# A change to a kernel

A Trainium2 kernel in Tile. Each change is traced through the code before it is run; then its result is given, and at the end why.

## The inputs

From the reference program:

~~~python
D_MODEL = 1024
BATCH = 1
SEQ = 1024
DEPTH = 1
HEAD_DIM = 64
D_MIX = D_MODEL
D_SSM = D_MIX // 4
D_ATTN = D_MIX // 2
D_CONV = D_MIX - D_SSM - D_ATTN
SSM_GROUP = 16
N_SSM_GROUPS = D_SSM // SSM_GROUP
SSM_STATE = 64
DT_MIN = 1e-3
DT_MAX = 1e-1
N_ATTN_HEADS = D_ATTN // HEAD_DIM
Q_BLOCK = 128
CONV_WIDTH = 3
N_CONV_HEADS = D_CONV // HEAD_DIM
N_OUT_HEADS = D_MIX // HEAD_DIM
D_IN = D_SSM + 3 * D_ATTN + N_ATTN_HEADS + 3 * D_CONV
N_EXPERTS = 16
N_GROUPS = 4
EXPERTS_PER_GROUP = N_EXPERTS // N_GROUPS
TOP_K = 2
D_EXPERT = D_MODEL // 2
EPS = 1e-6
kernel_name = "hymba_s5_fox_shortconv_grouped_moe"
~~~

The reference program's inputs, by name, type and shape:

~~~text
x: float32 [1, 1024, 1024]
c: float32 [1, 1024]
ada_w: float32 [1, 1024, 6144]
ada_b: float32 [1, 6144]
norm1_g: float32 [1, 1024]
w_in: float32 [1, 1024, 2568]
forget_b: float32 [1, 8]
lam_re: float32 [1, 16, 64]
lam_im: float32 [1, 16, 64]
log_dt: float32 [1, 16]
ssm_b_re: float32 [1, 16, 64, 16]
ssm_b_im: float32 [1, 16, 64, 16]
ssm_c_re: float32 [1, 16, 16, 64]
ssm_c_im: float32 [1, 16, 16, 64]
ssm_d: float32 [1, 256]
glu_w: float32 [1, 256, 256]
glu_b: float32 [1, 256]
q_norm_g: float32 [1, 64]
k_norm_g: float32 [1, 64]
conv_w: float32 [1, 3, 256]
out_norm_g: float32 [1, 1024]
w_out: float32 [1, 1024, 1024]
norm2_g: float32 [1, 1024]
w_router: float32 [1024, 16]
router_bias: float32 [16]
w_gate: float32 [1, 16, 1024, 512]
w_up: float32 [1, 16, 1024, 512]
w_down: float32 [1, 16, 512, 1024]
~~~

## The kernel

This version passes the check below. Parts that the changes do not touch are left out, as marked.

~~~python
import math
from contextlib import ExitStack
import concourse.bass as bass
import concourse.tile as tile
from concourse import mybir
from concourse._compat import with_exitstack
F32 = mybir.dt.float32
F32R = mybir.dt.float32r
BF16 = mybir.dt.bfloat16
I32 = mybir.dt.int32
AF = mybir.ActivationFunctionType
ALU = mybir.AluOpType
AX = mybir.AxisListType
PSUM = bass.MemoryType.PSUM
DRAM = bass.MemoryType.DRAM
P = 128
S = 1024
D = 1024
NT = S // P
KD = D // P
EPS = 1e-6
NH = 8
HD = 64
NE = 16
DE = 512
MAGIC = 12582912.0
RAW = 5
def ap_of(t, off, dims):
    return bass.AP(tensor=t.tensor, offset=t.offset + off, ap=[list(d) for d in dims])
def block_kernel(tc, I, out, dbg=None, upto="all"):
    nc = tc.nc
    V, A, G, T = nc.vector, nc.scalar, nc.gpsimd, nc.tensor
    dump = dbg if dbg is not None else (lambda name, ap: None)
    stack = ExitStack()
    with stack:
        _emit(tc, nc, V, A, G, T, I, out, dump, upto, stack)
def _emit(tc, nc, V, A, G, T, I, out, dump, upto, stack):
    enter = stack.enter_context
    cp = enter(tc.tile_pool(name="cp", bufs=1, side="left"))
    dp = enter(tc.tile_pool(name="dp", bufs=1, space=DRAM))
    def new_stack():
        es = ExitStack()
        stack.callback(es.close)
        return es
    def tt(o, a, b, op, eng=None):
        (eng or V).tensor_tensor(o, a, b, op=op)
    def rsqrt(pool, a, tag):
        shp = list(a.shape)
        i = pool.tile(shp, I32, name=tag + "_i", tag=tag + "_i")
        y = pool.tile(shp, F32, name=tag + "_y", tag=tag + "_y")
        t = pool.tile(shp, F32, name=tag + "_t", tag=tag + "_t")
        V.tensor_scalar(i, a.bitcast(I32), 1, None, op0=ALU.logical_shift_right)
        V.tensor_scalar(y[:].bitcast(I32), i, -1.0, float(0x5F3759DF), op0=ALU.mult, op1=ALU.add)
        for _ in range(3):
            V.scalar_tensor_tensor(t, y, -0.5, y, op0=ALU.mult, op1=ALU.mult)
            V.tensor_tensor(t, t, a, op=ALU.mult)
            V.scalar_tensor_tensor(y, t, 1.5, y, op0=ALU.add, op1=ALU.mult)
        return y
    def rms_scale(pool, ss, n, tag):
        m = pool.tile(list(ss.shape), F32, name=tag + "_m", tag=tag + "_m")
        V.tensor_scalar(m, ss, 1.0 / n, EPS, op0=ALU.mult, op1=ALU.add)
        return rsqrt(pool, m[:], tag)
    identF = cp.tile([P, P], F32, name="identF")
    G.memset(identF, 0.0)
    G.affine_select(out=identF, in_=identF, compare_op=ALU.not_equal, fill=1.0, base=0,
                    pattern=[[-1, P]], channel_multiplier=1)
    identR = cp.tile([P, P], F32R, name="identR")
    V.tensor_copy(identR, identF)
    identB = cp.tile([P, P], BF16, name="identB")
    V.tensor_copy(identB, identF)
    onesF = cp.tile([P, P], F32, name="onesF")
    V.memset(onesF, 1.0)
    triF = cp.tile([P, P], F32, name="triF")
    G.affine_select(out=triF, in_=onesF, compare_op=ALU.is_ge, fill=0.0, base=0,
                    pattern=[[1, P]], channel_multiplier=-1)
    triS = cp.tile([P, P], F32, name="triS")
    tt(triS, triF, identF, ALU.subtract)
    maskF = cp.tile([P, P], F32, name="maskF")
    G.memset(maskF, 0.0)
    G.affine_select(out=maskF, in_=maskF, compare_op=ALU.is_ge, fill=-1.0e30, base=0,
                    pattern=[[-1, P]], channel_multiplier=1)
    maskB = cp.tile([P, P], BF16, name="maskB")
    V.tensor_copy(maskB, maskF)
    blkF = cp.tile([P, P], F32, name="blkF")
    V.memset(blkF, 0.0)
    V.memset(blkF[0:64, 0:64], 1.0)
    V.memset(blkF[64:128, 64:128], 1.0)
    NPV = 48 + 8 + 8 + 8 + 6
    pv = cp.tile([P, NPV], F32, name="pv")
    prow = cp.tile([P, P], F32, name="prow")
    V.memset(prow, 0.0)
    r0 = 0
    for nm, n in (("ada_b", 48), ("norm1_g", 8), ("norm2_g", 8), ("out_norm_g", 8)):
        nc.sync.dma_start(out=prow[r0:r0 + n, :], in_=I[nm].rearrange("(r c) -> r c", c=P))
        r0 += n
    nc.sync.dma_start(out=prow[r0:r0 + 6, :], in_=I["conv_w"].rearrange("w (r c) -> (w r) c", c=P))
    adabT, n1T, n2T, ogT, cwT = pv[:, 0:48], pv[:, 48:56], pv[:, 56:64], pv[:, 64:72], pv[:, 72:78]
    c_act = cp.tile([P, 8], F32, name="c_act")
    c_in = cp.tile([P, 8], F32, name="c_in")
    nc.sync.dma_start(out=c_in, in_=I["c"].rearrange("o (p t) -> (o p) t", t=8))
    A.activation(c_act, c_in, AF.Silu)
    s1T = cp.tile([P, 8], F32, name="s1T")
    b1T = cp.tile([P, 8], F32, name="b1T")
    adaw = I["ada_w"].rearrange("(p t) n -> p t n", t=8)
    es_ps1 = new_stack()
    ps_mm = es_ps1.enter_context(tc.tile_pool(name="ps_mm", bufs=3, space=PSUM))
    ps_tp = es_ps1.enter_context(tc.tile_pool(name="ps_tp", bufs=3, space=PSUM))
    ps_ms = es_ps1.enter_context(tc.tile_pool(name="ps_ms", bufs=2, space=PSUM))
    es_h = new_stack()
    hp = es_h.enter_context(tc.tile_pool(name="hp", bufs=1, side="left"))
    hTh = hp.tile([P, KD, S], F32R, name="hTh")
    hTl = hp.tile([P, KD, S], F32R, name="hTl")
    with ExitStack() as es0:
        xp = es0.enter_context(tc.tile_pool(name="xp", bufs=4, side="left"))
        ap = es0.enter_context(tc.tile_pool(name="ap", bufs=6, side="left"))
        ac = es0.enter_context(tc.tile_pool(name="ac", bufs=1, side="left"))
        tp0 = es0.enter_context(tc.tile_pool(name="tp0", bufs=3, side="left"))
        pvp = ps_ms.tile([P, P], F32, name="pvp", tag="ms")
# ... lines 119 to 121 left out
        for half in (1, 0):
            acc = ac.tile([P, 1024], F32, name=f"acc{half}")
            accs[half] = acc
            for t in range(8):
                w = ap.tile([P, 1024], F32, name="adw", tag="adw")
                nc.sync.dma_start(out=w, in_=adaw[:, t, half * 1024:(half + 1) * 1024])
                if t == 0:
                    V.tensor_scalar(acc, w, c_act[:, 0:1], None, op0=ALU.mult)
                else:
                    V.scalar_tensor_tensor(acc, w, c_act[:, t:t + 1], acc, op0=ALU.mult, op1=ALU.add)
        sump = ps_ms.tile([P, 16], F32, name="sump", tag="ms")
# ... lines 133 to 142 left out
        for i in range(NT):
            xt = xp.tile([P, D], F32, name="xt", tag="xt")
            nc.gpsimd.dma_start(out=xt, in_=I["x"][i * P:(i + 1) * P, :])
            sq = tp0.tile([P, D], F32, name="sq", tag="sq", bufs=1)
            ss = tp0.tile([P, 1], F32, name="ss", tag="ss")
# ... lines 148 to 151 left out
            if i % 4 == 3:
                half = i // 4
                for k in range(KD):
                    pt = ps_tp.tile([P, 512], F32, name="pt", tag="tp")
                    for j in range(4):
                        T.transpose(pt[:, j * P:(j + 1) * P], xn_t[half * 4 + j][:, k * P:(k + 1) * P], identF)
                    h32 = tp0.tile([P, 512], F32, name="h32", tag="h32")
# ... lines 159 to 167 left out
    def load_split(pool, src, n, tag, kn=KD, raw_k=2, raw_bufs=3, bufs=2, scale=None):
        hi = pool.tile([P, kn, n], F32R, name=tag + "h", tag=tag + "h", bufs=bufs)
        lo = pool.tile([P, kn, n], F32R, name=tag + "l", tag=tag + "l", bufs=bufs)
        parts = src if isinstance(src, list) else [src]
        for k0 in range(0, kn, raw_k):
            raw = pool.tile([P, raw_k, n], F32, name=tag + "r", tag=tag + "r", bufs=raw_bufs)
# ... lines 174 to 178 left out
            for k in range(raw_k):
                kk = k0 + k
                if scale is None:
                    A.activation(hi[:, kk, :], raw[:, k, :], AF.Copy)
                    tt(lo[:, kk, :], raw[:, k, :], hi[:, kk, :].bitcast(F32), ALU.subtract)
                else:
                    A.activation(hi[:, kk, :], raw[:, k, :], AF.Copy, scale=scale[:, kk:kk + 1])
                    V.scalar_tensor_tensor(lo[:, kk, :], raw[:, k, :], scale[:, kk:kk + 1],
                                           hi[:, kk, :].bitcast(F32), op0=ALU.mult, op1=ALU.subtract)
        return hi, lo
    def mm3(o, sh, sl, mh, ml, kn=KD):
        for k in range(kn):
            T.matmul(o, lhsT=sh(k), rhs=mh(k), start=(k == 0), stop=False)
            T.matmul(o, lhsT=sl(k), rhs=mh(k), start=False, stop=False)
        for k in range(kn):
            T.matmul(o, lhsT=sh(k), rhs=ml(k), start=False, stop=(k == kn - 1))
    es_s5 = new_stack()
    s5 = es_s5.enter_context(tc.tile_pool(name="s5", bufs=1, side="right"))
    sm = es_s5.enter_context(tc.tile_pool(name="sm", bufs=1, side="right"))
    cnt = [0]
    def small(shape=(P, 8), dt=F32):
        cnt[0] += 1
        return sm.tile(list(shape), dt, name=f"sm{cnt[0]}")
    def ld8(nm):
        t = small()
        nc.gpsimd.dma_start(out=t, in_=ap_of(I[nm], 0, [[1, P], [P, 8]]))
        return t
# ... lines 206 to 210 left out
    def mul(a, b, shape=(P, 8)):
        o = small(shape)
        tt(o, a, b, ALU.mult)
        return o
    def rnd(x, scale):
        o = small()
        V.tensor_scalar(o, x, scale, MAGIC, op0=ALU.mult, op1=ALU.add)
        V.tensor_scalar(o, o, MAGIC, None, op0=ALU.subtract)
        return o
# ... lines 220 to 283 left out
    def cmul(o_re, o_im, ar, ai, br, bi, t1, t2, eng=None):
        tt(t1, ar, br, ALU.mult, eng)
        tt(t2, ai, bi, ALU.mult, eng)
        tt(o_re, t1, t2, ALU.subtract, eng)
        tt(t1, ar, bi, ALU.mult, eng)
        tt(t2, ai, br, ALU.mult, eng)
        tt(o_im, t1, t2, ALU.add, eng)
# ... lines 291 to 305 left out
    br_, bi_ = s5.tile([P, 8, 16], F32, name="br_"), s5.tile([P, 8, 16], F32, name="bi_")
    for t_, nm in ((br_, "ssm_b_re"), (bi_, "ssm_b_im")):
        nc.gpsimd.dma_start(out=t_, in_=ap_of(I[nm], 0, [[16, P], [2048, 8], [1, 16]]))
    bbr, bbi = s5.tile([P, 8, 16], F32, name="bbr"), s5.tile([P, 8, 16], F32, name="bbi")
# ... lines 310 to 313 left out
    ct = s5.tile([P, 2, P], F32, name="ct")
    cl = s5.tile([P, 2, P], F32, name="cl")
# ... lines 316 to 319 left out
    pc = ps_ms.tile([P, 2, P], F32, name="pc", tag="ms")
# ... lines 321 to 327 left out
    car = s5.tile([P, 8, 9, 16], F32, name="car")
    can = s5.tile([P, 8, 9, 16], F32, name="can")
    ta = s5.tile([P, 8, 9, 16], F32, name="ta", tag="ta")
    tb = s5.tile([P, 8, 9, 16], F32, name="tb", tag="tb")
# ... lines 332 to 338 left out
    wbt = s5.tile([P, 2, 8, 8, 16], F32, name="wbt", tag="wv")
# ... lines 340 to 349 left out
    wb = s5.tile([P, 2, 8, P], F32, name="wb", tag="wx")
    for n in range(2):
        for r4 in range(2):
            pt = ps_tp.tile([P, 512], F32, name="pt", tag="tp")
# ... lines 354 to 357 left out
    gk = s5.tile([16, 16, 8, 16], F32, name="gk", tag="uy")
    gkv = gk[:].rearrange("p (r t) d h -> p t r (d h)", t=2)
    for two in range(2):
        sl = slice(64 * two, 64 * two + 64)
        for r4 in range(2):
            pg = ps_ms.tile([16, 4, P], F32, name="pg", tag="ms")
# ... lines 364 to 370 left out
    dsk = s5.tile([16, 16], F32, name="dsk")
    nc.gpsimd.dma_start(out=dsk, in_=ap_of(I["ssm_d"], 0, [[1, 16], [16, 16]]))
    dsd = s5.tile([16, 16, 16], F32, name="dsd")
    tt(dsd, dsk[:, :, None].to_broadcast([16, 16, 16]), identF[:16, None, :16].to_broadcast([16, 16, 16]), ALU.mult)
    tt(gk[:, :, 0, :], gk[:, :, 0, :], dsd, ALU.add)
    kt = s5.tile([P, 16, P], F32, name="kt")
# ... lines 377 to 389 left out
    tr = s5.tile([P, 8, P], F32, name="tr")
    ti = s5.tile([P, 8, P], F32, name="ti")
    dec = s5.tile([P, 8, P], F32, name="dec")
    t1 = s5.tile([P, 8, P], F32, name="t1", tag="ta")
    t2 = s5.tile([P, 8, P], F32, name="t2", tag="tb")
# ... lines 395 to 409 left out
    wp = es_w.enter_context(tc.tile_pool(name="wp", bufs=2, side="left"))
# ... lines 411 to 413 left out
    u_tok = s5.tile([P, 16, 8, 16], F32, name="u_tok", tag="uy")
    f_sb = s5.tile([P, NH, 8], F32, name="f_sb")
    for j in range(8):
        pm = ps_mm.tile([P, 512], F32, name="pm", tag="mm")
# ... lines 418 to 422 left out
    fb = s5.tile([P, NH], F32, name="fb")
    nc.gpsimd.dma_start(out=fb, in_=ap_of(I["forget_b"], 0, [[0, P], [1, NH]]))
    cumd = dp.tile([NH, S], F32, name="cumd")
    with tc.tile_pool(name="fp", bufs=1, side="left") as fp:
        fl = fp.tile([P, NH, 8], F32, name="fl")
        tt(fl, f_sb, fb[:, :, None].to_broadcast([P, NH, 8]), ALU.add)
        na = fp.tile([P, NH, 8], F32, name="na")
        V.scalar_tensor_tensor(na, fl, -1.0, fl, op0=ALU.mult, op1=ALU.min)
        ex = fp.tile([P, NH, 8], F32, name="ex")
        A.activation(ex, na, AF.Exp)
        dn = fp.tile([P, NH, 8], F32, name="dn")
        V.tensor_scalar(dn, ex, 2.0, None, op0=ALU.add)
        V.reciprocal(dn, dn)
        sv = fp.tile([P, NH, 8], F32, name="sv")
        tt(sv, ex, dn, ALU.mult)
        s2 = fp.tile([P, NH, 8], F32, name="s2")
        tt(s2, sv, sv, ALU.mult)
        q = fp.tile([P, NH, 8], F32, name="q")
# ... lines 441 to 446 left out
        lf = fp.tile([P, NH, 8], F32, name="lf")
        V.scalar_tensor_tensor(lf, q, -2.0, fl, op0=ALU.mult, op1=ALU.add)
        d0 = fp.tile([P, NH, 8], F32, name="d0")
        V.memset(d0, 1.0)
        V.memset(d0[:, :, 0:1], 0.0)
        cu = fp.tile([P, NH, 8], F32, name="cu")
        V.tensor_tensor_scan(cu[:].rearrange("p h j -> p (h j)"), d0[:].rearrange("p h j -> p (h j)"),
                             lf[:].rearrange("p h j -> p (h j)"), 0.0, op0=ALU.mult, op1=ALU.add)
        tot = fp.tile([P, NH], F32, name="tot")
        V.tensor_copy(tot, cu[:, :, 7])
        po = ps_ms.tile([P, NH], F32, name="po", tag="ms")
        T.matmul(po, lhsT=triS, rhs=tot, start=True, stop=True)
        offs = fp.tile([P, NH], F32, name="offs")
        V.tensor_copy(offs, po)
        nq = fp.tile([P, NH, 8], F32, name="nq")
# ... lines 462 to 465 left out
    ug = s5.tile([P, 16, P], F32, name="ug")
    for r4 in range(4):
        pt = ps_tp.tile([P, 512], F32, name="pt", tag="tp")
# ... lines 469 to 471 left out
    vv = s5.tile([P, 2, 8, P], F32, name="vv", tag="wv")
    vr, vi = vv[:, 0], vv[:, 1]
    for r2 in range(4):
        px = ps_ms.tile([P, 2, 2, P], F32, name="px", tag="ms")
# ... lines 476 to 484 left out
    xx = s5.tile([P, 2, 8, P], F32, name="xx", tag="wx")
# ... lines 486 to 497 left out
    ys = s5.tile([P, 8, 256], F32, name="ys", tag="uy")
    ysv = ys[:].rearrange("p j (r t h) -> p t r j h", t=2, h=16)
    for two in range(2):
        sl = slice(64 * two, 64 * two + 64)
        for r4 in range(2):
            py = ps_ms.tile([P, 4, P], F32, name="py", tag="ms")
# ... lines 504 to 516 left out
    yd = dp.tile([S, 256], F32, name="yd")
    gluw = s5.tile([P, 2, 256], F32, name="gluw")
    nc.gpsimd.dma_start(out=gluw, in_=I["glu_w"].rearrange("(k p) n -> p k n", p=P))
    glub = s5.tile([P, 256], F32, name="glub")
    nc.gpsimd.dma_start(out=glub, in_=ap_of(I["glu_b"], 0, [[0, P], [1, 256]]))
    gt = s5.tile([P, 2, 8, P], F32, name="gt", tag="ug")
    for k in range(2):
        for j4 in range(2):
            pt = ps_tp.tile([P, 512], F32, name="pt", tag="tp")
# ... lines 526 to 528 left out
    yq = s5.tile([P, 8, 256], F32, name="yq", tag="wx")
    for j2 in range(4):
        pm = ps_ms.tile([P, 2, 256], F32, name="pgl", tag="ms")
# ... lines 532 to 539 left out
    ssy = s5.tile([P, 32], F32, name="ssy")
    V.tensor_reduce(ssy, yq[:].rearrange("p j (h d) -> p (j h) d", d=HD), axis=AX.X, op=ALU.add)
    rsy = rms_scale(s5, ssy[:], HD, "rsy")
    ysh = ys[:].rearrange("p j (h d) -> p (j h) d", d=HD)
# ... lines 544 to 546 left out
    cd = dp.tile([2, P, S], F32, name="cd")
    with tc.tile_pool(name="cv", bufs=1, side="left") as cv:
        hcs = cv.tile([P, 2, S], F32, name="hcs")
        zt = cv.tile([P, 2, S + 2], F32, name="zt")
        V.memset(zt[:, :, 0:2], 0.0)
        for nm, c0 in (("hc", 1800), ("cg", 2312), ("bg", 2056)):
            wh, wl = load_split(wp, w_in[:, :, c0:c0 + 256], 264 - 8, "w")
            for cc in range(2):
                for hf in range(2):
                    sl = slice(hf * 512, hf * 512 + 512)
                    cs_ = slice(cc * P, cc * P + P)
                    pm = ps_mm.tile([P, 512], F32, name="pm", tag="mm")
# ... lines 559 to 562 left out
                    elif nm == "cg":
                        tt(zt[:, cc, 2 + hf * 512:514 + hf * 512], pm, hcs[:, cc, sl], ALU.mult)
                    else:
                        tt(hcs[:, cc, sl], pm, hcs[:, cc, sl], ALU.mult)
                if nm == "cg":
# ... lines 568 to 573 left out
        for cc in range(2):
            for hf in range(2):
                sl = slice(hf * 512, hf * 512 + 512)
                A.activation(zt[:, cc, sl], hcs[:, cc, sl], AF.Square)
                pn = ps_mm.tile([P, 512], F32, name="pn", tag="mm")
# ... lines 579 to 589 left out
    kv = es_kv.enter_context(tc.tile_pool(name="kv", bufs=1, side="right"))
    kT = kv.tile([P, NH, S], F32R, name="kT")
    vs = kv.tile([P, NH, NT, P], F32R, name="vs")
    qd = dp.tile([S, 512], F32, name="qd")
    modd = dp.tile([1, 4096], F32, name="modd")
    with tc.tile_pool(name="pk", bufs=2, side="left") as pk:
        for b_ in range(8):
            c0 = 2048 + b_ * 512
            acc = pk.tile([P, 512], F32, name="acc2", tag="acc2", bufs=1)
            for t in range(8):
                w = pk.tile([P, 512], F32, name="adw2", tag="adw2", bufs=3)
                nc.gpsimd.dma_start(out=w, in_=adaw[:, t, c0:c0 + 512])
                if t == 0:
                    V.tensor_scalar(acc, w, c_act[:, 0:1], None, op0=ALU.mult)
                else:
                    V.scalar_tensor_tensor(acc, w, c_act[:, t:t + 1], acc, op0=ALU.mult, op1=ALU.add)
            pr = ps_ms.tile([1, 512], F32, name="pr", tag="ms")
            T.matmul(pr, lhsT=onesF[:, 0:1], rhs=acc, start=True, stop=True)
            row = pk.tile([1, 512], F32, name="row", tag="row", bufs=1)
# ... lines 609 to 611 left out
        gq = pk.tile([P, HD], F32, name="gq", bufs=1)
        gk_ = pk.tile([P, HD], F32, name="gk_", bufs=1)
# ... lines 614 to 616 left out
        def tok(i):
            return slice(i * P, (i + 1) * P)
        def project(c0, i, wh, wl):
            pm = ps_mm.tile([P, 512], F32, name="pm", tag="mm")
            mm3(pm[:, :256], lambda k: hTh[:, k, tok(i)], lambda k: hTl[:, k, tok(i)],
                lambda k: wh[:, k, :], lambda k: wl[:, k, :])
            return pm
        for which, base in (("k", 768), ("v", 1280), ("q", 256)):
            for hg in range(2):
                wh, wl = load_split(wp, w_in[:, :, base + hg * 256:base + hg * 256 + 256], 256, "w")
                for i4 in range(2):
                    if which != "v":
                        r32 = pk.tile([P, 16, HD], F32, name="r32", tag="r32")
                        sq = pk.tile([P, 16, HD], F32, name="sq", tag="sq", bufs=1)
                        ss = pk.tile([P, 16], F32, name="ss", tag="ss")
# ... lines 632 to 641 left out
                    if which == "v":
                        continue
                    V.tensor_reduce(ss, sq, axis=AX.X, op=ALU.add)
                    rs = rms_scale(pk, ss[:], HD, "rk")
                    tt(r32, r32, rs[:, :, None].to_broadcast([P, 16, HD]), ALU.mult)
# ... lines 647 to 652 left out
                    ks = pk.tile([P, 16, P], F32R, name="ks", tag="ks", bufs=1)
                    A.activation(ks[:, :, 0:HD], r32, AF.Copy)
                    tt(ks[:, :, HD:P], r32, ks[:, :, 0:HD].bitcast(F32), ALU.subtract)
                    for h in range(4):
                        pt = ps_tp.tile([P, 512], F32R, name="ptk", tag="tp")
# ... lines 658 to 669 left out
    op_ = es_o.enter_context(tc.tile_pool(name="op_", bufs=1, side="left"))
    o_all = op_.tile([P, NT, NH, HD], F32, name="o_all")
    l_all = op_.tile([P, NT, NH], F32, name="l_all")
    wo_src = I["w_out"].rearrange("(k p) n -> p k n", p=P)
    es_wo = new_stack()
    wo = es_wo.enter_context(tc.tile_pool(name="wo", bufs=1, side="left"))
    wos = [load_split(wo, wo_src[:, :, 0:512], 512, "wo0", raw_bufs=2, bufs=1, scale=ogT)]
    with ExitStack() as esa:
        pa = esa.enter_context(tc.tile_pool(name="pa", bufs=2, side="left"))
        ps_s = esa.enter_context(tc.tile_pool(name="ps_s", bufs=2, space=PSUM))
        ps_t = esa.enter_context(tc.tile_pool(name="ps_t", bufs=3, space=PSUM))
        ps_o = esa.enter_context(tc.tile_pool(name="ps_o", bufs=1, space=PSUM))
        def prep_q(qb, hg):
            q32 = pa.tile([P, 4, HD], F32, name="q32", tag="q32", bufs=3)
            nc.sync.dma_start(out=q32, in_=qd[qb * P:(qb + 1) * P, hg * 256:hg * 256 + 256].rearrange(
                "p (h d) -> p h d", d=HD))
            qs = pa.tile([P, 4, 3, HD], F32R, name="qs", tag="qs", bufs=2)
# ... lines 687 to 689 left out
            qt = pa.tile([P, 2, 4, P], F32R, name="qt", tag="qt", bufs=4)
            qf = qs[:].rearrange("p h s d -> p h (s d)")
            for n in range(2):
                pt = ps_t.tile([P, 512], F32R, name="ptq", tag="t")
                for h in range(4):
                    T.transpose(pt[:, h * P:(h + 1) * P], qf[:, h, n * HD:n * HD + P], identR)
                (A.copy if n else V.tensor_copy)(qt[:, n].rearrange("p h q -> p (h q)"), pt[:].bitcast(F32))
            return qt
        for m in range(4):
            W = 256 * (m + 1)
            for hg in range(2):
                qts = [prep_q(2 * m + b, hg) for b in range(2)]
                for h4 in range(4):
                    h = hg * 4 + h4
                    nq = pa.tile([P, S], F32, name="nqb", tag="nqb")
                    nc.sync.dma_start(out=nq[:, :W], in_=ap_of(cumd, h * S, [[0, P], [1, W]]))
                    ps = []
                    for b in range(2):
                        qb = 2 * m + b
                        w = P * (qb + 1)
                        sp = ps_s.tile([P, S], F32, name="sp", tag="s")
# ... lines 711 to 717 left out
                        lg = pa.tile([P, S], F32, name="lg", tag="lg", bufs=4)
                        mx = pa.tile([P, 1], F32, name="mx", tag="mx", bufs=4)
# ... lines 720 to 724 left out
                    po = ps_o.tile([P, 256], F32, name="po", tag="o")
                    for kp in range(m + 1):
                        last = kp == m
                        pt = ps_t.tile([P, 512], F32, name="ptp", tag="t")
                        for kb in range(2):
                            for b in range(2):
                                if last and kb == 1 and b == 0:
                                    continue
                                c0 = kb * 256 + (b * P if not (last and kb) else 0)
                                k0 = (2 * kp + kb) * P
                                T.transpose(pt[:, c0:c0 + P], ps[b][:, k0:k0 + P], identF)
                        n = 384 if last else 512
                        ph = pa.tile([P, 512], F32R, name="ph", tag="ph", bufs=3)
                        pl = pa.tile([P, 512], F32R, name="pl", tag="pl", bufs=3)
                        A.activation(ph[:, :n], pt[:, :n], AF.Copy)
                        tt(pl[:, :n], pt[:, :n], ph[:, :n].bitcast(F32), ALU.subtract)
                        for kb in range(2):
                            k = 2 * kp + kb
                            o_, r_ = (slice(P, 256), slice(256, 384)) if last and kb else (slice(0, 256), slice(kb * 256, kb * 256 + 256))
                            T.matmul(po[:, o_], lhsT=vs[:, h, k, :], rhs=ph[:, r_], start=(k == 0), stop=False)
                            T.matmul(po[:, o_], lhsT=vs[:, h, k, :], rhs=pl[:, r_], start=False, stop=bool(last and kb))
                    ot = pa.tile([P, 256], F32, name="ot", tag="ot", bufs=2)
                    A.activation(ot, po, AF.Copy)
                    pt = ps_t.tile([P, 512], F32, name="ptp", tag="t")
# ... lines 749 to 754 left out
        for m in range(2):
            sl = slice(m * 4, m * 4 + 4)
            ov = o_all[:, sl].rearrange("p i h d -> p (i h) d")
            sq = pa.tile([P, 32, HD], F32, name="sqo", tag="sqo", bufs=1)
            A.activation(sq, ov, AF.Square)
            ss = pa.tile([P, 32], F32, name="sso", tag="sso")
            V.tensor_reduce(ss, sq, axis=AX.X, op=ALU.add)
            lv = l_all[:, sl].rearrange("p i h -> p (i h)")
            l2 = pa.tile([P, 32], F32, name="l2", tag="l2")
# ... lines 764 to 771 left out
    h2d = dp.tile([S, D], F32, name="h2d")
    es_m = new_stack()
    mo = es_m.enter_context(tc.tile_pool(name="mo", bufs=1, side="right"))
    lgt = mo.tile([P, NT, NE], F32, name="lgt")
    with ExitStack() as esw:
        pw = esw.enter_context(tc.tile_pool(name="pw", bufs=2, side="left"))
        ps_w = esw.enter_context(tc.tile_pool(name="ps_w", bufs=4, space=PSUM))
        ps_y = esw.enter_context(tc.tile_pool(name="ps_y", bufs=3, space=PSUM))
        ps_r = esw.enter_context(tc.tile_pool(name="ps_r", bufs=1, space=PSUM))
        wos.append(load_split(pw, wo_src[:, :, 512:1024], 512, "wo1", raw_bufs=2, bufs=1, scale=ogT))
        wr = pw.tile([P, KD, NE], F32, name="wr", bufs=1)
        nc.gpsimd.dma_start(out=wr, in_=I["w_router"].rearrange("(k p) e -> p k e", p=P))
        rows = []
        for n, nm in enumerate(("g1r", "b2r", "s2r")):
            r = pw.tile([P, D], F32, name=nm, bufs=1)
# ... lines 787 to 789 left out
        n2r = pw.tile([P, D], F32, name="n2r", tag="sq", bufs=1)
        nc.gpsimd.dma_start(out=n2r, in_=ap_of(I["norm2_g"], 0, [[0, P], [1, D]]))
        V.scalar_tensor_tensor(s2r, s2r, 1.0, n2r, op0=ALU.add, op1=ALU.mult)
        for i in range(NT):
            ysm = pw.tile([P, 256], F32, name="ysm", tag="ysm")
            nc.sync.dma_start(out=ysm, in_=yd[i * P:(i + 1) * P, :])
            cvt = pw.tile([P, 2, P], F32, name="cvt", tag="cvt")
            nc.sync.dma_start(out=cvt, in_=cd[:, :, i * P:(i + 1) * P].rearrange("k p t -> p k t"))
            xt = pw.tile([P, D], F32, name="xt2", tag="xt2")
            nc.sync.dma_start(out=xt, in_=I["x"][i * P:(i + 1) * P, :])
            yh = pw.tile([P, KD, P], F32R, name="yh", tag="yh", bufs=2)
            yl = pw.tile([P, KD, P], F32R, name="yl", tag="yl", bufs=2)
            of = o_all[:, i].rearrange("p h d -> p (h d)")
            for k0, n in ((0, 2), (2, 4)):
                pt = ps_y.tile([P, 512], F32, name="pty", tag="y")
                for k in range(n):
                    src = ysm[:, k * P:(k + 1) * P] if k0 == 0 else of[:, k * P:(k + 1) * P]
                    T.transpose(pt[:, k * P:(k + 1) * P], src, identF)
                yv = yh[:, k0:k0 + n, :].rearrange("p k t -> p (k t)")
# ... lines 809 to 812 left out
            x1 = pw.tile([P, D], F32, name="x1", tag="x1")
            for n in range(2):
                pm = ps_w.tile([P, 512], F32, name="pmw", tag="w")
# ... lines 816 to 821 left out
            sq = pw.tile([P, D], F32, name="sqw", tag="sq", bufs=1)
            ss = pw.tile([P, 1], F32, name="ssw", tag="ssw")
            A.activation(sq, x1, AF.Square, accum_out=ss)
            rs = rms_scale(pw, ss[:], D, "rw")
            h2 = pw.tile([P, D], F32, name="h2", tag="h2")
# ... lines 827 to 829 left out
            hT = pw.tile([P, KD, P], F32, name="h2T", tag="h2T", bufs=1)
            for k0 in (0, 4):
                pt = ps_y.tile([P, 512], F32, name="pty", tag="y")
# ... lines 833 to 835 left out
            pl = ps_r.tile([P, NE], F32, name="plr", tag="r")
# ... lines 837 to 845 left out
    with ExitStack() as esr:
        pr_ = esr.enter_context(tc.tile_pool(name="pr_", bufs=1, side="left"))
        ps_q = esr.enter_context(tc.tile_pool(name="ps_q", bufs=1, space=PSUM))
        rbb = pr_.tile([P, NE], F32, name="rbb")
        nc.gpsimd.dma_start(out=rbb, in_=ap_of(I["router_bias"], 0, [[0, P], [1, NE]]))
        def rt(name, *shape):
            return pr_.tile([P, *shape], F32, name=name)
# ... lines 853 to 860 left out
        gs = rt("gs", NT, 4)
        V.tensor_reduce(gs[:].rearrange("p t g -> p (t g)"), pairs, axis=AX.X, op=ALU.max)
        desc = rt("desc", NE)
        descI = pr_.tile([P, NE], I32, name="descI")
        G.iota(descI, pattern=[[-1, NE]], base=NE, channel_multiplier=0)
        V.tensor_copy(desc, descI)
        def first_max(x, n, nm):
            mx = rt(nm + "m", NT)
            V.tensor_reduce(mx, x, axis=AX.X, op=ALU.max)
            key = rt(nm + "k", NT, n)
            tt(key, x, mx[:, :, None].to_broadcast([P, NT, n]), ALU.is_equal)
            tt(key, key, desc[:, None, 0:n].to_broadcast([P, NT, n]), ALU.mult)
            V.tensor_reduce(mx, key, axis=AX.X, op=ALU.max)
            oh = rt(nm + "o", NT, n)
            tt(oh, key, mx[:, :, None].to_broadcast([P, NT, n]), ALU.is_equal)
            return oh
# ... lines 877 to 889 left out
        ws = rt("ws", NT)
        V.tensor_reduce(ws, wt, axis=AX.X, op=ALU.add)
        V.reciprocal(ws, ws)
        tt(wt, wt, ws[:, :, None].to_broadcast([P, NT, NE]), ALU.mult)
# ... lines 894 to 900 left out
        pcs = ps_q.tile([P, NT * NE], F32, name="pcs")
        T.matmul(pcs, lhsT=triF, rhs=fl_(mask), start=True, stop=False)
        T.matmul(pcs, lhsT=onesF, rhs=fl_(pre), start=False, stop=True)
        pn_ = ps_q.tile([P, NE], F32, name="pn_")
        T.matmul(pn_, lhsT=onesF, rhs=total, start=True, stop=True)
        tokI = pr_.tile([P, NT], I32, name="tokI")
        G.iota(tokI, pattern=[[P, NT]], base=0, channel_multiplier=1)
# ... lines 908 to 918 left out
        slot = mo.tile([P, NE, NT], F32, name="slot")
        tt(slot[:].rearrange("p e t -> p t e"), cs1, ns, ALU.add)
        cnt_i = mo.tile([1, 3, NE], I32, name="cnt_i")
        cf = pr_.tile([1, 3, NE], F32, name="cf")
# ... lines 923 to 930 left out
        V.memset(cf[:, 2, :], 0.0)
        V.tensor_reduce(cf[:, 2, 0:1], big[0:1, :], axis=AX.X, op=ALU.add)
        V.tensor_copy(cnt_i, cf)
        cols = mo.tile([P, NE, NT, 5], BF16, name="cols")
# ... lines 935 to 945 left out
        iotaI = pr_.tile([P, 192], I32, name="iotaI")
        G.iota(iotaI, pattern=[[1, 192]], base=0, channel_multiplier=0)
        iota = mo.tile([P, 192], BF16, name="iota")
        V.tensor_copy(iota, iotaI)
        ii = mo.tile([P, 64], F32, name="ii")
        tt(ii, identF[:, 0:64], identF[:, 64:128], ALU.add)
    dump("slot", slot)
    if upto == "route":
        return
    pool = es_m.enter_context(tc.tile_pool(name="px", bufs=1, side="left"))
    wpool = es_m.enter_context(tc.tile_pool(name="wx", bufs=16, side="left"))
    ps_x = es_m.enter_context(tc.tile_pool(name="ps_x", bufs=3, space=PSUM))
    ps_g = es_m.enter_context(tc.tile_pool(name="ps_g", bufs=2, space=PSUM))
    ps_d = es_m.enter_context(tc.tile_pool(name="ps_d", bufs=2, space=PSUM))
    ps_l = es_m.enter_context(tc.tile_pool(name="ps_l", bufs=1, space=PSUM))
    es_m.enter_context(tc.manual_schedule())
    g2r = pool.tile([P, D], F32, name="g2r")
    nc.scalar.dma_start(out=g2r, in_=ap_of(modd, 3 * D, [[0, P], [1, D]]))
    raws, pieces = {}, {}
    def load_raw(e, n):
        raw = wpool.tile([P, 2, 512], F32, name="wer", tag="wer", bufs=RAW)
        if n < 8:
            w = I["w_gate" if n < 4 else "w_up"][e].rearrange("(k p) f -> p k f", p=P)
            k = 2 * (n % 4)
            nc.sync.dma_start(out=raw, in_=w[:, k:k + 2, :])
        else:
            w = I["w_down"][e]
            k = n - 8
            nc.sync.dma_start(out=raw[:].rearrange("p a b -> p (a b)"), in_=w[k * P:(k + 1) * P, :])
        raws[e, n] = raw
    def split_piece(e, n):
        raw = raws.pop((e, n))
        hi = wpool.tile([P, 2, 512], F32R, name="weh", tag="weh")
        lo = wpool.tile([P, 2, 512], F32R, name="wel", tag="wel")
        for q in range(2):
            A.activation(hi[:, q, :], raw[:, q, :], AF.Copy)
            eng = G if (q == 1 and n % 2 == 1) else V
            tt(lo[:, q, :], raw[:, q, :], hi[:, q, :].bitcast(F32), ALU.subtract, eng)
        pieces[e, n] = hi, lo
    order = [(e, n) for e in range(NE) for n in range(12)]
    at = [0, 0]
    def ahead(loads, splits):
        for _ in range(splits):
            if at[1] < len(order):
                while at[0] <= at[1]:
                    load_raw(*order[at[0]])
                    at[0] += 1
                split_piece(*order[at[1]])
                at[1] += 1
            if at[0] < min(len(order), at[1] + RAW):
                load_raw(*order[at[0]])
                at[0] += 1
        while loads and at[0] < min(len(order), at[1] + RAW):
            load_raw(*order[at[0]])
            at[0] += 1
            loads -= 1
    def onehot(cur, n):
        oh = pool.tile([P, NT, n], BF16, name="oh", tag="oh")
        for t in range(NT):
            V.tensor_scalar(oh[:, t, :], iota[:, :n], cur[:, t:t + 1], None, op0=ALU.is_equal)
        return oh
    def lookup(e, oh, small):
        n = 1 + small
        pk_ = ps_l.tile([P, 2, 5], F32, name="pk_", tag="l")
        for t in range(NT):
            T.matmul(pk_[:, 0, :], lhsT=oh[:, t, 0:P], rhs=cols[:, e, t, :], start=(t == 0), stop=(t == NT - 1))
        if small:
            for c in range(2):
                for t in range(NT):
                    T.matmul(pk_[64 * c:64 * c + 64, 1, :], lhsT=oh[:, t, P:P + 64], rhs=cols[:, e, t, :],
                             start=(t == 0), stop=(t == NT - 1))
        lk = pool.tile([P, 2, 8], F32, name="lk", tag="lk")
        V.tensor_copy(lk[:, :n, 0:5], pk_[:, :n])
        idx = pool.tile([P, 2], I32, name="idx", tag="idx", bufs=3)
        V.scalar_tensor_tensor(idx[:, :n], lk[:, :n, 0], float(P), lk[:, :n, 1], op0=ALU.mult, op1=ALU.add)
        wgt = pool.tile([P, 2], F32, name="wgt", tag="wgt", bufs=3)
        V.tensor_reduce(wgt[:, :n], lk[:, :n, 2:5], axis=AX.X, op=ALU.add)
        return idx, wgt
    def gather(ix, n, tag):
        xg = pool.tile([P, D], F32, name=tag, tag=tag)
        G.indirect_dma_start(out=xg[:n, :], out_offset=None, in_=h2d[:, :],
                             in_offset=bass.IndirectOffsetOnAxis(ap=ix[:n, :], axis=0))
        return xg
    def scatter_add(y, ix, n):
        G.indirect_dma_start(out=out[:, :], out_offset=bass.IndirectOffsetOnAxis(ap=ix[:n, :], axis=0),
                             in_=y[:n, :], in_offset=None, compute_op=ALU.add)
    def x_tiles():
        return (pool.tile([P, KD, P], F32R, name="xh", tag="xh", bufs=2),
                pool.tile([P, KD, P], F32R, name="xl", tag="xl"))
    def x_T(xg, k0):
        pt = ps_x.tile([P, 512], F32, name="ptx", tag="x")
        for k in range(4):
            T.transpose(pt[:, k * P:(k + 1) * P], xg[:, (k0 + k) * P:(k0 + k + 1) * P], identF)
        return pt
    def x_split(x, pt, k0):
        hv = x[0][:, k0:k0 + 4, :].rearrange("p k t -> p (k t)")
        A.activation(hv, pt, AF.Copy)
        tt(x[1][:, k0:k0 + 4, :].rearrange("p k t -> p (k t)"), pt, hv.bitcast(F32), ALU.subtract)
    def up_half(e, x, j, k, pg):
        hi, lo = pieces[e, j * 4 + k // 2]
        q = k % 2
        T.matmul(pg, lhsT=x[0][:, k, :], rhs=hi[:, q, :], start=(k == 0), stop=False)
        T.matmul(pg, lhsT=x[1][:, k, :], rhs=hi[:, q, :], start=False, stop=False)
        T.matmul(pg, lhsT=x[0][:, k, :], rhs=lo[:, q, :], start=False, stop=(k == KD - 1))
    def hid_T(hid):
        pt = ps_x.tile([P, 512], F32, name="pth", tag="x")
        for k in range(4):
            T.transpose(pt[:, k * P:(k + 1) * P], hid[:, k * P:(k + 1) * P], identF)
        return pt
    def h_split(pt):
        hh = pool.tile([P, 4, P], F32R, name="hh", tag="hh")
        hl = pool.tile([P, 4, P], F32R, name="hl", tag="hl")
        hv = hh[:].rearrange("p k t -> p (k t)")
        A.activation(hv, pt, AF.Copy)
        tt(hl[:].rearrange("p k t -> p (k t)"), pt, hv.bitcast(F32), ALU.subtract)
        return hh, hl
    def down_mm(e, h):
        pds = []
        for n in range(2):
            pd = ps_d.tile([P, 512], F32, name="pd", tag="d")
            for k in range(4):
                hi, lo = pieces[e, 8 + k]
                T.matmul(pd, lhsT=h[0][:, k, :], rhs=hi[:, n, :], start=(k == 0), stop=False)
                T.matmul(pd, lhsT=h[0][:, k, :], rhs=lo[:, n, :], start=False, stop=False)
            for k in range(4):
                T.matmul(pd, lhsT=h[1][:, k, :], rhs=pieces[e, 8 + k][0][:, n, :], start=False, stop=(k == 3))
            pds.append(pd)
        return pds
    def y_out(pds, wgt):
        y = pool.tile([P, D], F32, name="y", tag="y")
        for n in range(2):
            sl = slice(n * 512, n * 512 + 512)
            V.scalar_tensor_tensor(y[:, sl], pds[n], wgt, g2r[:, sl], op0=ALU.mult, op1=ALU.mult)
        return y
    def small_block(e, idx, wgt, xg):
        xp = pool.tile([P, KD, P], F32R, name="xp", tag="xh", bufs=2)
        pt = ps_x.tile([P, 8, 64], F32, name="pts", tag="x")
        for k in range(KD):
            T.transpose(pt[:, k, :], xg[:64, k * P:(k + 1) * P], identF[:64, :64])
        A.activation(xp[:, :, 0:64], pt, AF.Copy)
        tt(xp[:, :, 64:P], pt, xp[:, :, 0:64].bitcast(F32), ALU.subtract)
        pt = ps_x.tile([P, 2, 4, 64], F32, name="ptg", tag="x")
        gu = []
        for j in range(2):
            pg = ps_g.tile([P, 512], F32, name="pgs", tag="g")
            for k in range(KD):
                hi, lo = pieces[e, j * 4 + k // 2]
                T.matmul(pg, lhsT=xp[:, k, :], rhs=hi[:, k % 2, :], start=(k == 0), stop=False)
                T.matmul(pg, lhsT=xp[:, k, :], rhs=lo[:, k % 2, :], start=False, stop=(k == KD - 1))
            sb = pool.tile([P, 512], F32, name="sb", tag="hid", bufs=2)
            for n in range(2):
                sl = slice(n * 256, n * 256 + 256)
                (V.tensor_copy if n else A.copy)(sb[:, sl], pg[:, sl])
            gu.append(sb)
        for j in range(2):
            for k in range(4):
                T.matmul(pt[:, j, k, :], lhsT=gu[j][:, k * P:(k + 1) * P], rhs=ii, start=True, stop=True)
        hs = pool.tile([P, 4, 64], F32, name="hs", tag="hs")
        A.activation(hs, pt[:, 0], AF.Silu)
        tt(hs, hs, pt[:, 1], ALU.mult)
        hp_ = pool.tile([P, 4, P], F32R, name="hp_", tag="hh")
        A.activation(hp_[:, :, 0:64], hs, AF.Copy)
        tt(hp_[:, :, 64:P], hs, hp_[:, :, 0:64].bitcast(F32), ALU.subtract)
        pds = []
        for n in range(2):
            pd = ps_d.tile([P, 512], F32, name="pds", tag="d")
            for k in range(4):
                hi, lo = pieces[e, 8 + k]
                T.matmul(pd, lhsT=hp_[:, k, :], rhs=hi[:, n, :], start=(k == 0), stop=False)
                T.matmul(pd, lhsT=hp_[:, k, :], rhs=lo[:, n, :], start=False, stop=(k == 3))
            pds.append(pd)
        y = y_out(pds, wgt[:, 1:2])
        y2 = pool.tile([64, D], F32, name="y2", tag="y2")
        nc.scalar.dma_start(out=y2, in_=y[64:P, :])
        scatter_add(y, idx[:, 1:2], 64)
        scatter_add(y2, idx[:, 1:2], 64)
    look = {}
    ahead(RAW, 0)
    for e in range(2):
        look[e] = lookup(e, onehot(slot[:, e, :], 192), True)
        if e == 0:
            xg, xgs = gather(look[0][0][:, 0:1], P, "xg"), gather(look[0][0][:, 1:2], 64, "xgs")
    ahead(0, 2)
    x = x_tiles()
    for k0 in (0, 4):
        x_split(x, x_T(xg, k0), k0)
    ahead(0, 10)
    for e in range(NE):
        more = e + 1 < NE
        idx, wgt = look[e]
        few = nc.values_load(cnt_i[:, 0, e:e + 1], min_val=0, max_val=1)
        with tc.If(few > 0):
            small_block(e, idx, wgt, xgs)
        if more:
            nidx = look[e + 1][0]
            xg, xgs = gather(nidx[:, 0:1], P, "xg"), gather(nidx[:, 1:2], 64, "xgs")
        pg = [ps_g.tile([P, 512], F32, name="pg", tag="g") for _ in range(2)]
        ahead(0, 4)
        if e + 2 < NE:
            oh = onehot(slot[:, e + 2, :], 192)
        for k in range(KD):
            up_half(e, x, 0, k, pg[0])
            if k % 2:
                ahead(0, 1)
        hid = pool.tile([P, 512], F32, name="hid", tag="hid", bufs=2)
        A.activation(hid, pg[0], AF.Silu)
        for k in range(KD):
            up_half(e, x, 1, k, pg[1])
            if k in (1, 3, 5):
                ahead(0, 1)
        tt(hid, hid, pg[1], ALU.mult)
        if more:
            nx = x_tiles()
            px0 = x_T(xg, 0)
            x_split(nx, px0, 0)
        if e + 2 < NE:
            look[e + 2] = lookup(e + 2, oh, True)
        h = h_split(hid_T(hid))
        if more:
            x_split(nx, x_T(xg, 4), 4)
        pds = down_mm(e, h)
        ahead(0, 1)
        scatter_add(y_out(pds, wgt[:, 0:1]), idx[:, 0:1], P)
        if more:
            x = nx
    many = nc.values_load(cnt_i[:, 2, 0:1], min_val=0, max_val=NE)
    with tc.If(many > 0):
        for e in range(NE):
            n_b = nc.values_load(cnt_i[:, 1, e:e + 1], min_val=1, max_val=NT)
            with tc.If(n_b > 1):
                for n in range(12):
                    load_raw(e, n)
                    split_piece(e, n)
                cur = pool.tile([P, NT], F32, name="cur", tag="cur")
                V.tensor_copy(cur, slot[:, e, :])
                with tc.For_i(1, n_b, 1):
                    V.tensor_scalar(cur, cur, float(-P), None, op0=ALU.add)
                    idx, wgt = lookup(e, onehot(cur, P), False)
                    xg = gather(idx[:, 0:1], P, "xg")
                    x = x_tiles()
                    for k0 in (0, 4):
                        x_split(x, x_T(xg, k0), k0)
                    pg = [ps_g.tile([P, 512], F32, name="pg", tag="g") for _ in range(2)]
                    for j in range(2):
                        for k in range(KD):
                            up_half(e, x, j, k, pg[j])
                    hid = pool.tile([P, 512], F32, name="hid", tag="hid", bufs=2)
                    A.activation(hid, pg[0], AF.Silu)
                    tt(hid, hid, pg[1], ALU.mult)
                    pds = down_mm(e, h_split(hid_T(hid)))
                    scatter_add(y_out(pds, wgt[:, 0:1]), idx[:, 0:1], P)
    es_m.close()
_INS = ['x', 'c', 'ada_w', 'ada_b', 'norm1_g', 'w_in', 'forget_b', 'lam_re', 'lam_im', 'log_dt',
        'ssm_b_re', 'ssm_b_im', 'ssm_c_re', 'ssm_c_im', 'ssm_d', 'glu_w', 'glu_b', 'q_norm_g', 'k_norm_g',
        'conv_w', 'out_norm_g', 'w_out', 'norm2_g', 'w_router', 'router_bias', 'w_gate', 'w_up', 'w_down']
_WHOLE = ('c', 'w_router', 'router_bias')
def kernel(**inputs):
    import numpy as _np
    import concourse.bacc as _bacc
    from concourse.bass_utils import run_bass_kernel_spmd as _run
    nc = _bacc.Bacc("TRN2", target_bir_lowering=False, num_devices=1)
    arrays, aps = {}, {}
    for name in _INS:
        a = _np.ascontiguousarray(_np.asarray(inputs[name]))
        arrays[f"in_{name}_dram"] = a
        t = nc.dram_tensor(f"in_{name}_dram", a.shape, mybir.dt.from_np(a.dtype), kind="ExternalInput").ap()
        aps[name] = t if name in _WHOLE else t[0]
    o = nc.dram_tensor("out_0_dram", (1, S, D), F32, kind="ExternalOutput").ap()
    with tile.TileContext(nc) as tc:
        block_kernel(tc, aps, o[0])
    r = _run(nc, [arrays], core_ids=[0])
    return r.results[0]["out_0_dram"]
~~~

## The check

Each version is built for the chip and then run in the instruction-level simulator with its race detector on. The run must end, and the outputs must be finite and agree with the reference within bounds. A version can fail by a data race, a semaphore race, a deadlock, NaN or inf, wrong values, a read of memory that it has not written, or a refusal by the build. The simulator fills memory that was never written with NaN and refuses most reads of bytes that still belong to an earlier tile. Tile gives a tile its slot at its first write; tiles of one tag take their slots in the order in which the code first writes them, while other ready work may be reordered; a deadlock over slots is found when the kernel is built.

## Change 1, to the kernel above

~~~diff
--- before.py
+++ after.py
@@ -24,7 +24,7 @@
 NE = 16
 DE = 512
 MAGIC = 12582912.0
-RAW = 5
+RAW = 8
 def ap_of(t, off, dims):
     return bass.AP(tensor=t.tensor, offset=t.offset + off, ap=[list(d) for d in dims])
 def block_kernel(tc, I, out, dbg=None, upto="all"):
@@ -1022,7 +1022,7 @@
         V.tensor_reduce(wgt[:, :n], lk[:, :n, 2:5], axis=AX.X, op=ALU.add)
         return idx, wgt
     def gather(ix, n, tag):
-        xg = pool.tile([P, D], F32, name=tag, tag=tag)
+        xg = pool.tile([P if n == P else 64, D], F32, name="xg", tag=tag)
         G.indirect_dma_start(out=xg[:n, :], out_offset=None, in_=h2d[:, :],
                              in_offset=bass.IndirectOffsetOnAxis(ap=ix[:n, :], axis=0))
         return xg
@@ -1072,7 +1072,7 @@
             pds.append(pd)
         return pds
     def y_out(pds, wgt):
-        y = pool.tile([P, D], F32, name="y", tag="y")
+        y = pool.tile([P, D], F32, name="y", tag="xg")
         for n in range(2):
             sl = slice(n * 512, n * 512 + 512)
             V.scalar_tensor_tensor(y[:, sl], pds[n], wgt, g2r[:, sl], op0=ALU.mult, op1=ALU.mult)
@@ -1115,7 +1115,7 @@
                 T.matmul(pd, lhsT=hp_[:, k, :], rhs=lo[:, n, :], start=False, stop=(k == 3))
             pds.append(pd)
         y = y_out(pds, wgt[:, 1:2])
-        y2 = pool.tile([64, D], F32, name="y2", tag="y2")
+        y2 = pool.tile([64, D], F32, name="y2", tag="xgs")
         nc.scalar.dma_start(out=y2, in_=y[64:P, :])
         scatter_add(y, idx[:, 1:2], 64)
         scatter_add(y2, idx[:, 1:2], 64)
~~~

### Trace

1. The hunks, in order.
- `RAW` goes from 5 to 8: the slots of tag "wer" in `wpool` (`[P, 2, 512]` fp32) and the lookahead bound `at[1] + RAW` in `ahead`.
- `gather`: the tile is `[64, D]` when `n` is 64 and is named "xg". The tags stay "xg" and "xgs".
- `y_out`: `y` (`[P, D]` fp32) moves from tag "y" to tag "xg" in `pool`.
- `small_block`: `y2` (`[64, D]` fp32) moves from tag "y2" to tag "xgs".

2. Space per partition. A "wer" slot is 2 × 512 × 4 = 4096 bytes, so three more add 12288. Tags "y" and "y2" vanish, 1024 × 4 = 4096 bytes each, 8192 in all. The `[64, D]` gather tile keeps 4096 bytes a row. Net growth is 4096 bytes. The full total is not formed here, because some lines are left out.

3. Can the deeper lookahead overrun "wer"? `ahead(RAW, 0)` loads pieces 0 to 7 into 8 slots. In `ahead(0, 2)`, the first trip splits piece 0, sets `at[1]` to 1 and loads piece 8, since 8 < 9. The second splits piece 1 and loads piece 9. In a middle trip with `at[1]` = 100, piece 107 is the newest load. At the end `min(len(order), ...)` stops the loads at 192. Each load reuses the slot of a piece whose `split_piece` was already written, so 8 slots suffice.

4. The smaller gather tile. The writer is `out=xg[:n, :]` with `n` = 64, and the reader is `xg[:64, k * P:(k + 1) * P]` in `small_block`. Both cover partitions 0 to 63, exactly the new shape.

5. `y` under tag "xg". `pool` is opened with `bufs=1` and neither tile overrides it, so the tag has one slot. The tiles in code order:
- Before the loop: `xg` for expert 0 is gathered, then read only by `x_T(xg, k0)` for `k0` = 0 and 4.
- e = 0: inside `tc.If(few > 0)`, `y` is written by `y_out`, read by `dma_start(out=y2, in_=y[64:P, :])` and `scatter_add(y, idx[:, 1:2], 64)`. The earlier `xg` has no reader left, and all uses of `y` lie inside the block.
- Then `xg` for expert 1 is gathered and read by `x_T(xg, 0)` and `x_T(xg, 4)`. Only after `down_mm` does `y_out(pds, wgt[:, 0:1])` write the next `y`, which `scatter_add` reads.
- e = 7 repeats this. At e = 15 `more` is false, so two `y` tiles follow each other with no gather between.
- In the `For_i` body the order is gather, both `x_T`, then `y_out`.

Is an `xg` read after a `y` takes its slot? The last read, `x_split(nx, x_T(xg, 4), 4)`, stands before `pds = down_mm(e, h)` in every trip, and it needs nothing from `y`. Both halves `n` = 0, 1 of `y` are written before any read. The lifetimes are disjoint.

6. `y2` under tag "xgs", also one slot. Before the loop `gather(look[0][0][:, 1:2], 64, "xgs")` writes the tile outside any `If`. At e = 0 its only readers are the eight `T.transpose(pt[:, k, :], xg[:64, ...])` at the top of `small_block`, inside `tc.If(few > 0)`. `y2` is first written near the bottom of that same block. As plain dataflow the transposes precede `y2` through `xp`, `pg`, `hs`, `pds` and `y`, so the two lifetimes look disjoint.

7. Does the slot come free inside the block? Tile releases a tile after all its accessors, and it schedules the body of an `If` as one discrete unit that is not interleaved with outside instructions. The gathered tile belongs to the outer code and must be released whether or not `few > 0` holds. Seen from there, its last accessor is the whole block, so the release follows the block. The write `nc.scalar.dma_start(out=y2, ...)` needs that single slot before the block can end. The block waits for the slot, and the slot waits for the block. This corrects the impression of step 6. Step 5 differs: the `xg` ahead of each `If` has its last reader before the block starts. The same pattern recurs for every e up to 15, each with the `xgs` gathered in the previous trip. The step is an inference: it rests on the block being indivisible.

8. Forecast. Steps 3 to 5 close on printed lines. The 4096 added bytes could exhaust SBUF, but no sum shows it. The cycle of step 7 does not depend on data or timing, arises at the first `If` (e = 0), and a deadlock over slots is found at build. It ranks first, and the version is expected to deadlock on tag "xgs".

Verdict before the run: it deadlocks (chance of passing: 22 in 100).

### Result

The version deadlocked.

~~~text
DeadlockException: Deadlock detected!
Tile y2_7900 (needed by I-7901, InstDMACopy from kernel.py::1119) is waiting for a slot of tag 'xgs' of pool 'px' (bufs=1); all of that tag's slots are held by xg_7641.
If the tiles on a line above must be live at the same time, raise bufs= for their tag or give some of them another tag.
  line 1214, in kernel: with tile.TileContext(nc) as tc:
~~~

## Trying a fix

Step 7 found this: `y2_7900`, first written by I-7901, the DMA at line 1119, waits for the one "xgs" slot held by `xg_7641`, the gathered tile. `y2` needs a slot that comes free inside the block: `xp` leaves one in "xh", at the same 4096 bytes.

~~~diff
--- before.py
+++ after.py
@@ -1116,5 +1116,5 @@
             pds.append(pd)
         y = y_out(pds, wgt[:, 1:2])
-        y2 = pool.tile([64, D], F32, name="y2", tag="xgs")
+        y2 = pool.tile([64, D], F32, name="y2", tag="xh", bufs=2)
         nc.scalar.dma_start(out=y2, in_=y[64:P, :])
         scatter_add(y, idx[:, 1:2], 64)
~~~

Outer `x` holds one "xh" slot; `xp` holds the other until its gate and up matmuls end, before `y`, which `y2` copies. So `y2` can follow `xp` inside the block, and `nx` comes after. The patch adds no bytes. Printed tiles live in the expert phase sum to about 209200 of roughly 212992 bytes, so a separate 4096-byte slot would likely overflow. Left-out tiles remain the chief risk. Chance of passing: 88 in 100.

The patched version deadlocked.

~~~text
DeadlockException: Deadlock detected!
Tile xp_7812 (needed by I-7811, BassTileConditionalBlock from kernel.py::1137) is waiting for a slot of tag 'xh' of pool 'px' (bufs=2); only 1 of that tag's slots is held (by xh_7701), but this control-flow block can't start until as many are free as its body uses.
If the tiles on a line above must be live at the same time, raise bufs= for their tag or give some of them another tag.
  line 1214, in kernel: with tile.TileContext(nc) as tc:
~~~

### A second try, on top of the first

The cause of the first try holds, but its patch fell short. The message names `xp_7812`, the conditional block of line 1137, and tag "xh" with bufs=2, one slot held by `xh_7701`, the live `x`. Before the patch the body wrote one "xh" tile, `xp`; with `y2` it writes two. The block cannot start until as many slots are free as its body uses, so handing the slot of `xp` on inside the body did not lower that demand: it wants two, and `x` keeps one until `up_half` after the block. `y2` needs a tag with a free slot at block entry that no other body tile uses. "oh" is one: every `onehot` tile is read by its `lookup` in code before the next expert block, and `small_block` writes none. Tags "xl" and "xgs" are held, and `y` fills "xg".

~~~diff
--- before.py
+++ after.py
@@ -1116,5 +1116,5 @@
             pds.append(pd)
         y = y_out(pds, wgt[:, 1:2])
-        y2 = pool.tile([64, D], F32, name="y2", tag="xh", bufs=2)
+        y2 = pool.tile([64, D], F32, name="y2", tag="oh")
         nc.scalar.dma_start(out=y2, in_=y[64:P, :])
         scatter_add(y, idx[:, 1:2], 64)
~~~

The body again asks for one "xh" slot, with one free, and for the single "oh" slot, which the last `lookup` has left. The `onehot` for e + 2 comes after the block. The "oh" slot grows from 3072 to 4096 bytes, so the printed sum becomes about 210200 of roughly 212992. Left-out tiles could still break that margin, and the tight total is the main risk. Chance of passing: 87 in 100.

The patched version passed the check.

The run confirms that `y2` under "oh" removes the deadlock and that the version fits in SBUF and agrees with the reference; it was not run on a chip. The patch cures the fault. It gives up the sharing of "xgs": the "oh" slot grows by 1024 bytes, and the next `onehot` write must wait for the last use of `y2`. `RAW = 8`, the smaller gather tile and `y` under "xg" were checked together with it. The second try asked for more than the rule does when it wanted a tag that no other body tile uses: tiles of one body may follow each other on a slot, as the twelve "wer" tiles of the `tc.If(n_b > 1)` body do on `RAW` slots, if the slots that the body uses are free at its start.

## Why change 1 failed

The deciding rule is that a tile written outside an `If` and read inside it keeps its slot until the block ends, which fits Tile's scheduling of an `If` body as one unit. The first try met a second rule, as its message puts it: this block can't start until as many "xh" slots are free as its body uses. Before the change, `y2` was safe because it had its own tag "y2".

On a chip. The build stops while the instructions are being ordered, so no program exists and nothing reaches a chip.

The trace in hindsight. Step 7 decided the case and holds. Its placing of the release was an inference, marked as such, and the first message agrees with it. Step 2 left the SBUF total open because of left-out lines. Its net growth of 4096 bytes is right, and the patched version, which adds 1024 bytes to that, still fits. The patched version keeps `RAW = 8` and `y` under tag "xg", so steps 3 and 5 hold as well.

To carry over. When a change moves a tile into an existing `bufs=1` tag, check whether the new tile is first written inside a `tc.If` block while an outer tile of that tag is still to be read, in the block or after it. Disjoint dataflow inside the block does not free the slot. With more slots, check that as many are free at the block's start as its body uses for the tiles first written in it.
